# A change to a kernel

A Trainium2 kernel in Tile. Each change is traced through the code before it is run; then its result is given, and at the end why.

## The inputs

From the reference program:

~~~python
D_MODEL = 2048
BATCH = 1
SEQ = 256
DEPTH = 1
CTX_LEN = 256
GRID_W = 64
Q_BLOCK = 128
ROPE_THETA = 10000.0
EPS = 1e-6
ADA_CHUNKS = 6
A_HEADS = 16
A_KV_HEADS = 4
A_HEAD_DIM = 128
B_HEADS = 8
B_HEAD_DIM = 64
B_V_DIM = 2 * B_HEAD_DIM
A_Q = A_HEADS * A_HEAD_DIM
A_KV = A_KV_HEADS * A_HEAD_DIM
B_QK = B_HEADS * 2 * B_HEAD_DIM
B_V = B_HEADS * B_V_DIM
KV_WIDTH = 2 * A_KV + B_QK + B_V
IN_WIDTH = KV_WIDTH + A_Q + B_QK + 2 * D_MODEL
D_FF = -(-8 * D_MODEL // (3 * 256)) * 256
kernel_name = "hybrid_gqa_diffattn_prefix_dit_block"
_drawn_inputs = setup_inputs
def setup_inputs(seed: int = 0) -> dict:
    key = jax.random.key(seed)
    ks = jax.random.split(key, 24)
    f32 = jnp.float32
    L = DEPTH
    def w(k, shape, fan_in, s=1.0):
        return jax.random.normal(k, shape, f32) * (s * fan_in ** -0.5)
    def gain(k, shape):
        return 1.0 + 0.05 * jax.random.normal(k, shape, f32)
    return {
        'x': jax.random.normal(ks[0], (BATCH, SEQ, D_MODEL), f32),
        'c': jax.random.normal(ks[1], (BATCH, D_MODEL), f32),
        'ctx': jax.random.normal(ks[2], (BATCH, CTX_LEN, D_MODEL), f32),
        'c_ctx': jax.random.normal(ks[3], (D_MODEL,), f32),
        'w_ada': w(ks[4], (L, D_MODEL, ADA_CHUNKS * D_MODEL), D_MODEL, 0.5),
        'b_ada': 0.02 * jax.random.normal(ks[5], (L, ADA_CHUNKS * D_MODEL), f32),
        'norm1_g': gain(ks[6], (L, D_MODEL)),
        'w_in': w(ks[7], (L, D_MODEL, IN_WIDTH), D_MODEL),
        'q_norm_a': gain(ks[8], (L, A_HEAD_DIM)),
        'k_norm_a': gain(ks[9], (L, A_HEAD_DIM)),
        'q_norm_b': gain(ks[10], (L, B_HEAD_DIM)),
        'k_norm_b': gain(ks[11], (L, B_HEAD_DIM)),
        'lam_q1': 0.1 * jax.random.normal(ks[12], (L, B_HEAD_DIM), f32),
        'lam_k1': 0.1 * jax.random.normal(ks[13], (L, B_HEAD_DIM), f32),
        'lam_q2': 0.1 * jax.random.normal(ks[14], (L, B_HEAD_DIM), f32),
        'lam_k2': 0.1 * jax.random.normal(ks[15], (L, B_HEAD_DIM), f32),
        'subln_g': gain(ks[16], (L, B_V_DIM)),
        'w_br_a': w(ks[17], (L, A_Q, D_MODEL), A_Q),
        'w_br_b': w(ks[18], (L, B_V, D_MODEL), B_V),
        'w_out': w(ks[19], (L, D_MODEL, D_MODEL), D_MODEL),
        'norm2_g': gain(ks[20], (L, D_MODEL)),
        'w_ff_gate': w(ks[21], (L, D_MODEL, D_FF), D_MODEL),
        'w_ff_up': w(ks[22], (L, D_MODEL, D_FF), D_MODEL),
        'w_ff_down': w(ks[23], (L, D_FF, D_MODEL), D_FF),
    }
def setup_inputs(seed=0):
    import zlib
    import numpy as np
    out = dict(_drawn_inputs(seed))
    spreads = {}
    factors = {'norm1_g': 8.0,
     'q_norm_a': 8.0,
     'k_norm_a': 8.0,
     'q_norm_b': 8.0,
     'k_norm_b': 8.0,
     'lam_q1': 8.0,
     'lam_k1': 4.166,
     'lam_q2': 64.0,
     'lam_k2': 8.0,
     'subln_g': 7.505,
     'norm2_g': 3.681}
    for name, (base, spread) in spreads.items():
        noise = np.random.default_rng([zlib.crc32(name.encode()), seed]).standard_normal(out[name].shape)
        drawn = base * np.exp(spread * noise) if base else spread * noise
        out[name] = __import__('jax').numpy.asarray(drawn.astype(out[name].dtype))
    for name, factor in factors.items():
        out[name] = (out[name] * factor).astype(out[name].dtype)
    return out
~~~

## The kernel

This version passes the check below. Parts that the changes do not touch are left out, as marked.

~~~python
import math
from contextlib import ExitStack
import numpy as np
import concourse.bass as bass
import concourse.tile as tile
from concourse import mybir
from concourse._compat import with_exitstack
from concourse.masks import make_identity
F32 = mybir.dt.float32
F32R = mybir.dt.float32r
AF = mybir.ActivationFunctionType
ALU = mybir.AluOpType
AX = mybir.AxisListType
P = 128
D = 2048
NKT = D // P
SEQ = 256
CTX = 256
GRID_W = 64
ROPE_THETA = 10000.0
EPS = 1e-6
AH, AKV, AD = 16, 4, 128
BH, BD, BV = 8, 64, 128
KVW = 3072
# ... lines 25 to 28 left out
DFF = 5632
LAM_INIT = 0.8 - 0.6 * math.exp(-0.3 * 0)
CG = 512
WK = 2
WRAW = 7
BIG = 15
WHI = 3
WLO = 3
TURN = 3
TURN2 = 5
STEPS = ((0, 1), (1, 1), (2, 2), (4, 4), (8, 4), (12, 4))
@with_exitstack
def hybrid_block(ctx: ExitStack, tc: tile.TileContext, t: dict, out: bass.AP):
    nc = tc.nc
    big = ctx.enter_context(tc.tile_pool(name="big", bufs=BIG))
    wp = ctx.enter_context(tc.tile_pool(name="wp", bufs=3))
    tab = ctx.enter_context(tc.tile_pool(name="tab", bufs=1))
    scr = ctx.enter_context(tc.tile_pool(name="scr", bufs=2))
    sm = ctx.enter_context(tc.tile_pool(name="sm", bufs=4))
    dram = ctx.enter_context(tc.tile_pool(name="dram", bufs=1, space=bass.MemoryType.DRAM))
    psum = ctx.enter_context(tc.tile_pool(name="psum", bufs=2, space=bass.MemoryType.PSUM))
    def big_tile(name, dt=F32):
        return big.tile([P, 2048], dt, tag="big", name=name)
    def mm_ps(name="mm"):
        return psum.tile([P, CG], F32, tag="mm", bufs=4, name=name)
    def tp_ps(name="tp"):
        return psum.tile([P, CG], F32, tag="tp", bufs=2, name=name)
    def s_ps(name="s"):
        return psum.tile([P, CG], F32, tag="s", bufs=2, name=name)
    def scratch(name, n=CG, dt=F32, tag="scr", bufs=3):
        return scr.tile([P, n], dt, tag=tag, bufs=bufs, name=name)
    def small(name, n):
        return sm.tile([P, n], F32, tag=f"sm{n}", name=name)
    ident = tab.tile([P, P], F32, name="ident")
    make_identity(nc, ident)
    neghalf = tab.tile([P, 8], F32, name="neghalf")
    nc.gpsimd.memset(neghalf, -0.5)
    ones = tab.tile([P, 32], F32, name="ones")
# ... lines 67 to 69 left out
    head = scratch("head", P)[0:80, :]
# ... lines 71 to 73 left out
    sums = tab.tile([P, 24], F32, name="sums")
    ssq, r_tok = sums[:, 0:20].rearrange("p (i q) -> p i q", i=4), sums[:, 20:24]
    nc.gpsimd.memset(sums, EPS)
    tok_in = [big_tile(f"tok{q}").rearrange("p (i c) -> p i c", i=4) for q in range(4)]
    def load_tokens(src, i):
        for q in range(4):
            nc.sync.dma_start(out=tok_in[q][:, i, :], in_=src[0, i % 2 * P:(i % 2 + 1) * P, q * CG:(q + 1) * CG])
# ... lines 81 to 84 left out
    vt = tab.tile([P, 80], F32, name="vt")
# ... lines 86 to 89 left out
    last_pow = []
    def rstd_of(ss, n, dim, name, by=1.0):
        r = small(name, n)
        nc.vector.tensor_scalar(out=r, in0=ss, scalar1=by / dim, scalar2=EPS * by, op0=ALU.mult, op1=ALU.add)
        last_pow.append(nc.gpsimd.tensor_tensor(out=r, in0=r, in1=neghalf[:, 0:n], op=ALU.pow))
        return r
# ... lines 96 to 106 left out
        last_pow.append(nc.gpsimd.tensor_tensor(out=r, in0=r, in1=neghalf[:, 0:1], op=ALU.pow))
        return r
    def row_scale(i, r):
        xt = tok_in[0][:, i, 0:P]
        nc.vector.tensor_scalar(out=xt, in0=xt, scalar1=r, scalar2=None, op0=ALU.mult)
    r_of = []
    def spread_rstd():
        r_all = big_tile("r_all")[:, 0:4 * P].rearrange("p (i c) -> p i c", i=4)
        r_of.append(r_all)
        diag = scratch("diag")
        nc.vector.tensor_tensor(out=diag.rearrange("p (i c) -> p i c", i=4), in0=ident.unsqueeze(1).to_broadcast([P, 4, P]),
                                in1=r_tok.unsqueeze(2).to_broadcast([P, 4, P]), op=ALU.mult)
        ps = tp_ps("r_all")
        for g in range(4):
            nc.tensor.matmul(ps[32 * g:32 * g + 32, :], lhsT=ones, rhs=diag, start=True, stop=True)
        nc.scalar.copy(out=r_all, in_=ps.rearrange("p (i c) -> p i c", i=4))
    tok_t = {}
    def load_turned(q):
        tok_t[q] = big_tile(f"tok_t{q}").rearrange("p (i k c) -> p i k c", i=4, c=P)
        k0 = 1 if q == 0 else 0
        for i, nm in ((2, "x_t"), (0, "ctx_t")):
            nc.sync.dma_start(out=tok_t[q][:, i:i + 2, k0:], in_=t[nm][q].rearrange("p i (k c) -> p i k c", c=P)[:, :, k0:])
    def small_loads():
        kept = tab.tile([P, BV + AD + BD], F32, name="kept")
        nc.sync.dma_start(out=kept, in_=t["kept"].partition_broadcast(P).rearrange("p l d -> p (l d)"))
        used = scratch("used", 4 * BD + AD + BD, tag="p", bufs=4)
        nc.sync.dma_start(out=used, in_=t["used"].partition_broadcast(P).rearrange("p l d -> p (l d)"))
        turns_in = scratch("cs", 2 * AD + 2 * BD, tag="p", bufs=4)
        nc.sync.dma_start(out=turns_in, in_=t["rope"])
        lamv = used[:, 0:4 * BD].rearrange("p (i c) -> p i c", i=4)
        gains = {"ka": kept[:, BV:BV + AD], "kb": kept[:, BV + AD:], "qa": used[:, 4 * BD:4 * BD + AD], "qb": used[:, 4 * BD + AD:]}
        cosin = {"a": turns_in[:, 0:2 * AD].rearrange("p (i w c) -> p i w c", i=2, w=2),
                 "b": turns_in[:, 2 * AD:].rearrange("p (i w c) -> p i w c", i=2, w=2)}
        return lamv, kept[:, 0:BV], gains, cosin
    rope = {}
    neglam = sums[:, 8:9]
    def tables():
        for br, hd in (("a", AD), ("b", BD)):
            half = hd // 2
            for qk in ("q", "k"):
                g, tb = gains[qk + br], tab.tile([P, 2, 2, hd], F32, name=f"rp_{qk}{br}")
                for i in range(2):
                    for w in range(2):
                        for h in range(2):
                            nc.gpsimd.tensor_tensor(out=tb[:, i, w, h * half:(h + 1) * half], in0=cosin[br][:, i, w, :],
                                                    in1=g[:, h * half:(h + 1) * half], op=ALU.mult)
                rope[qk + br] = tb
    def lambdas():
        nc.vector.tensor_scalar(out=gsub, in0=gsub, scalar1=1.0 - LAM_INIT, scalar2=None, op0=ALU.mult)
        nc.vector.tensor_tensor(out=lamv[:, 0:2, :], in0=lamv[:, 0:2, :], in1=lamv[:, 2:4, :], op=ALU.mult)
        lam = small("lam", 2)
        nc.vector.tensor_reduce(out=lam, in_=lamv[:, 0:2, :], axis=AX.X, op=ALU.add)
        nc.scalar.activation(out=lam, in_=lam, func=AF.Exp)
        nc.vector.tensor_tensor(out=neglam, in0=lam[:, 1:2], in1=lam[:, 0:1], op=ALU.subtract)
        nc.vector.tensor_scalar(out=neglam, in0=neglam, scalar1=-LAM_INIT, scalar2=None, op0=ALU.add)
    last_hi, last_lo = [], []
    def load_raw(r0, c0, n=2):
        raw = wp.tile([P, WK, CG], F32, tag="wraw", bufs=WRAW, name="wraw")
        nc.sync.dma_start(out=raw[:, 0:n], in_=w_in[r0:r0 + P, c0:c0 + n * CG].rearrange("p (k c) -> p k c", c=CG))
        return raw
    def load_pair(r0, c0):
        return split_w(load_raw(r0, c0), WK)
    def load_w(src, r0, c0, nk=WK, in_big=False):
        raw = wp.tile([P, WK, CG], F32, tag="wraw", bufs=WRAW, name="wraw")
        nc.sync.dma_start(out=raw[:, 0:nk], in_=src[r0:r0 + nk * P, c0:c0 + CG].rearrange("(k p) c -> p k c", p=P))
        return split_w(raw, nk, in_big)
    def split_w(raw, nk, in_big=False, by=None):
        if in_big:
            both = big_tile("wbig", F32R).rearrange("p (h k c) -> p h k c", h=2, c=CG)
            hi, lo = both[:, 0], both[:, 1]
        else:
            hi = wp.tile([P, WK, CG], F32R, tag="whi", bufs=WHI, name="whi")
            lo = wp.tile([P, WK, CG], F32R, tag="wlo", bufs=WLO, name="wlo")
        last_hi.append(nc.scalar.copy(out=hi[:, 0:nk], in_=raw[:, 0:nk]))
        last_lo.append((by or nc.vector).tensor_tensor(out=lo[:, 0:nk], in0=raw[:, 0:nk], in1=hi[:, 0:nk].bitcast(F32), op=ALU.subtract))
        return hi, lo
    def mm3(ps, ah, al, wh, wl, first, last, skip=False):
        nc.tensor.matmul(ps, lhsT=ah, rhs=wh, start=first, stop=False, skip_group_check=skip)
        nc.tensor.matmul(ps, lhsT=ah, rhs=wl, start=False, stop=False, skip_group_check=skip)
        return nc.tensor.matmul(ps, lhsT=al, rhs=wh, start=False, stop=last, skip_group_check=skip)
    def split(hi, lo, src):
        nc.scalar.copy(out=hi, in_=src)
        nc.vector.tensor_tensor(out=lo, in0=src, in1=hi.bitcast(F32), op=ALU.subtract)
    class Parts:
        def __init__(self, name, nkt):
            self.name, self.nkt, self.tiles = name, nkt, {}
        def tile4(self, g):
            if g not in self.tiles:
                self.tiles[g] = big_tile(f"{self.name}{g}", F32R).rearrange("p (h k c) -> p h k c", h=2, c=SEQ)
            return self.tiles[g]
        def at(self, kt, c0=0, n=SEQ):
            v = self.tile4(kt // 4)
            return v[:, 0, kt % 4, c0:c0 + n], v[:, 1, kt % 4, c0:c0 + n]
        def four(self, g, c0=0, n=SEQ):
            v = self.tile4(g)
            return v[:, 0, :, c0:c0 + n], v[:, 1, :, c0:c0 + n]
    w_in = t["w_in"][0]
    w_ada = t["w_ada"][0]
    xT = Parts("xT", NKT)
    acc = {}
    for nm, n in (("ka", 1), ("va", 1), ("kb", 2), ("vb", 2)):
        acc[nm] = [big_tile(f"{nm}{i}") for i in range(n)]
    kv_of = [("ka", 0), ("va", 0), ("kb", 0), ("kb", 1), ("vb", 0), ("vb", 1)]
    def ada_cond(k0, nk):
        ncol = nk * P
        kk = 2 * CG // ncol
        n0 = k0 * P * 2 * D // (P * 2 * CG)
        mod = []
        for part in range(2):
            aps = s_ps("ada")
            held = []
            for q in range(0, NKT, kk):
                wt = wp.tile([P, 2 * CG], F32, tag="wraw", bufs=WRAW, name="wada").rearrange("p (k c) -> p k c", c=ncol)
                nc.sync.dma_start(out=wt, in_=t["ada_t"][n0].rearrange("p (k c) -> p k c", c=ncol))
                n0 += 1
                held += [(q + j, wt[:, j, :]) for j in range(kk)]
                last = q + kk == NKT
                if len(held) < 4 * kk and not last:
                    continue
                for k, rhs in held:
# ... lines 227 to 251 left out
    cT_of = {}
    def modulated(k0, nk):
        shift, scale = cond_of[k0]
        cT = big_tile("cT", F32R).rearrange("p (h k c) -> p h k c", h=2, c=CTX)
# ... lines 256 to 272 left out
    def keep_busy(n):
        idle = mm_ps("idle")
        with tc.issue_after(last_pe[0].ins):
            for _ in range(n):
                nc.tensor.transpose(out=idle[:, 0:P], in_=ident, identity=ident)
    def mod_first(tok):
        k0, nk = steps[0]
        shift, scale = cond_of[k0]
        w, c0 = (0, (tok - 2) * P) if tok >= 2 else (1, tok * P)
# ... lines 282 to 287 left out
        hi, lo = [v[:, x, 0, c0:c0 + P] for x in range(2)]
# ... lines 289 to 291 left out
        last_first.append(nc.vector.tensor_tensor(out=lo, in0=hx, in1=hi.bitcast(F32), op=ALU.subtract))
        firsts[tok] = hi, lo
    def kv_first(tok, cgs):
        hi, lo = firsts[tok]
        ps = {cg: mm_ps() for cg in cgs}
        for cg in cgs:
# ... lines 298 to 300 left out
        for cg in cgs:
            last_pe[0] = nc.tensor.matmul(ps[cg], lhsT=lo, rhs=ws0[cg][0], start=False, stop=True)
        for cg in cgs:
# ... lines 304 to 309 left out
    paired = {}
    def kv_group(k0, nk, cg, first=False):
        nm, idx = kv_of[cg]
        toks = (2, 3, 0, 1)
        ps = {}
        for tok in toks:
            ps[tok] = mm_ps()
        by = 1 if first else WK
        order = [(j, tok) for jj in range(0, nk, by) for tok in toks for j in range(jj, min(jj + by, nk))]
        wt = {}
        for n, (j, tok) in enumerate(order):
            if j // WK not in wt:
                if nk > 1:
                    wt[j // WK] = load_w(w_in, (k0 + j) * P, cg * CG, WK)
                else:
                    if cg % 2 == 0:
                        two = load_pair(k0 * P, cg * CG) if cg else load_w(w_in, k0 * P, 0, 1)
                        paired.update({cg + x: [h[:, x:x + 1] for h in two] for x in range(2)})
                    wt[0] = paired[cg]
            wh, wl = wt[j // WK]
            if tok >= 2:
                ah, al = xT.at(k0 + j, (tok - 2) * P, P)
            else:
                s0 = max(k for k in cT_of if k <= k0 + j)
                ah, al = [cT_of[s0][:, x, k0 + j - s0, tok * P:(tok + 1) * P] for x in range(2)]
            mm3(ps[tok], ah, al, wh[:, j % WK], wl[:, j % WK], j == 0, j == nk - 1)
            if j == nk - 1:
                dst = acc[nm][idx][:, tok * CG:(tok + 1) * CG]
                if first:
                    nc.scalar.copy(out=dst, in_=ps[tok])
                else:
                    nc.vector.tensor_tensor(out=dst, in0=ps[tok], in1=dst, op=ALU.add)
            if (n + 1) % (4 if first else 8) == 0 and n + 1 < len(order):
                yield None
        yield None
    def ada_pieces(a, chunk):
        for kt, hf in [(kt, hf) for kt in range(NKT) for hf in range(2)]:
            wt = wp.tile([P, 1024], F32, tag="wraw", bufs=WRAW, name="wada2")
            nc.sync.dma_start(out=wt, in_=w_ada[kt * P:(kt + 1) * P, chunk * D + hf * 1024: chunk * D + (hf + 1) * 1024])
            dst = a[:, hf * 1024:(hf + 1) * 1024]
            yield None
            with tc.issue_after(last_lo[-1].ins):
                if kt == 0:
                    nc.vector.tensor_scalar(out=dst, in0=wt, scalar1=sc[:, 0, 0:1], scalar2=None, op0=ALU.mult)
                else:
                    nc.vector.scalar_tensor_tensor(out=dst, in0=wt, scalar=sc[:, 0, kt:kt + 1], in1=dst, op0=ALU.mult, op1=ALU.add)
    row_d = dram.tile([4, 4, CG], F32, name="row_d")
    def rows_of(src, name):
        r = scratch(name)
        for g in range(4):
            nc.gpsimd.dma_start(out=r[32 * g:32 * g + 32, :],
                                in_=src[:, g * CG:(g + 1) * CG].partition_broadcast(32).rearrange("p l d -> p (l d)"))
        return r
    def ada_row(a, chunk, i, gain=None):
        sb = rows_of(t["b_ada"][:, chunk * D:(chunk + 1) * D], "adac_sb")
        ps = s_ps("adac")
        for g in range(4):
            nc.tensor.matmul(ps[32 * g:32 * g + 32, :], lhsT=ones, rhs=a[:, g * CG:(g + 1) * CG], start=True, stop=True)
        nc.vector.tensor_tensor(out=sb, in0=ps, in1=sb, op=ALU.add)
        if gain is not None:
            gr = rows_of(gain, "adac_g")
            nc.vector.scalar_tensor_tensor(out=sb, in0=sb, scalar=1.0, in1=gr, op0=ALU.add, op1=ALU.mult)
        nc.gpsimd.dma_start(out=row_d[i], in_=sb.rearrange("(g m) c -> g m c", m=32)[:, 0, :])
    def ada_everywhere(name, i):
        a = big_tile(name)
        nc.gpsimd.dma_start(out=a, in_=row_d[i].rearrange("(l g) c -> l (g c)", l=1).partition_broadcast(P).rearrange("p l d -> p (l d)"))
        return a
    def norm_rope(src, br, qk, tok):
        hd = AD if br == "a" else BD
        nh = CG // hd
        half = hd // 2
        sq = scratch("sq", tag="sq", bufs=2)
        nc.scalar.activation(out=sq, in_=src, func=AF.Square)
        ss = small("ss", nh)
        nc.vector.tensor_reduce(out=ss, in_=sq.rearrange("p (h d) -> p h d", d=hd), axis=AX.X, op=ALU.add)
        r = rstd_of(ss, nh, hd, "rstd", hd if qk == "q" else 1.0)
        s3 = src.rearrange("p (h d) -> p h d", d=hd)
        o = scratch("nr", tag="nr", bufs=2)
        o3 = o.rearrange("p (h d) -> p h d", d=hd)
        if tok is None:
            nc.vector.tensor_tensor(out=o3, in0=s3, in1=gains["k" + br].unsqueeze(1).to_broadcast([P, nh, hd]), op=ALU.mult)
        else:
            tb = rope[qk + br]
            nc.vector.tensor_tensor(out=o3, in0=s3, in1=tb[:, tok, 0, :].unsqueeze(1).to_broadcast([P, nh, hd]), op=ALU.mult)
            b3 = sq.rearrange("p (h d) -> p h d", d=hd)
            nc.vector.tensor_tensor(out=b3, in0=s3, in1=tb[:, tok, 1, :].unsqueeze(1).to_broadcast([P, nh, hd]), op=ALU.mult)
            nc.vector.tensor_tensor(out=o3[:, :, 0:half], in0=o3[:, :, 0:half], in1=b3[:, :, half:hd], op=ALU.subtract)
            nc.vector.tensor_tensor(out=o3[:, :, half:hd], in0=o3[:, :, half:hd], in1=b3[:, :, 0:half], op=ALU.add)
        nc.vector.tensor_tensor(out=o3, in0=o3, in1=r.unsqueeze(2).to_broadcast([P, nh, hd]), op=ALU.mult)
        return o
    kT = {}
    def keys(br, idx):
        kT[br, idx] = [big_tile(f"k{br}T{idx}", F32R).rearrange("p (h k) -> p h k", h=4) for _ in range(2)]
        held = None
        for tok in (0, 1, 2, 3, None):
            if tok is not None:
                o = norm_rope(acc["k" + br][idx][:, tok * CG:(tok + 1) * CG], br, "k", None if tok < 2 else tok - 2)
            if held:
# ... lines 408 to 411 left out
                dst = [k[:, :, h_tok * P:(h_tok + 1) * P] for k in kT[br, idx]]
                src = tp.rearrange("p (h q) -> p h q", h=4)
                split(*dst, src)
            held = None if tok is None else (o, tok)
            yield None
    v_a = []
    def values_a():
        va = acc["va"][0]
        hi, lo = big_tile("vah", F32R), big_tile("val", F32R)
        v_a.extend(v.rearrange("p (t c) -> p t c", c=CG) for v in (hi, lo))
        for tok in range(4):
            sl = slice(tok * CG, (tok + 1) * CG)
            split(hi[:, sl], lo[:, sl], va[:, sl])
            yield None
    a_done = []
    def keys_a():
        yield from keys("a", 0)
        yield from values_a()
        a_done.append(True)
    def take(gen, n):
        for _ in range(n):
            if next(gen, gen) is gen:
                return
    def drain(gen):
        for _ in gen:
            pass
    def ada_later():
        for i, (chunk, gain) in enumerate(((2, None), (4, t["norm2_g"]), (3, None))):
            a = big_tile(f"ada{chunk}")
            yield from ada_pieces(a, chunk)
            ada_row(a, chunk, i, gain)
    late = []
    def after(n, fn):
        late.append([n, fn])
    def tick():
        for e in list(late):
            e[0] -= 1
            if e[0] <= 0:
                late.remove(e)
                e[1]()
    def flush():
        while late:
            late.pop(0)[1]()
    BATCH = ((), (1, 4), (0, 1, 2, 3), (0, 1, 2, 3), (0, 1, 2, 3), ())
    steps = STEPS
    drain(ada_cond(*steps[0]))
    ws0 = {}
    def hold(cg, by=None):
        n = 2 if cg else 1
        wh, wl = split_w(raws[cg], n, by=by)
        for j in range(n):
            ws0[cg + j] = wh[:, j], wl[:, j]
    raws = {}
    for tok in (2, 3, 0, 1):
        load_tokens(t["x"] if tok >= 2 else t["ctx"], tok)
        if tok == 2:
            for cg in (2, 4):
                raws[cg] = load_raw(0, cg * CG)
            with tc.issue_after(last_asb[-1].ins):
                hold(2)
        elif tok == 3:
            raws[0] = load_raw(0, 0, 1)
    for tok, todo in ((2, ((2, (2, 3)), (2, (4, 5)))), (3, ((3, (2, 3)), (3, (4, 5)), (2, (0,)), (3, (0,)))),
# ... lines 475 to 482 left out
        if tok >= 2:
            with tc.issue_after(first_hi[-1].ins):
                hold(*((4, nc.gpsimd) if tok == 2 else (0,)))
        for of in todo:
            kv_first(*of)
    group_1 = kv_group(0, 2, 1, True)
    next(group_1)
    load_turned(0)
    spread_rstd()
    drain(ada_cond(*steps[1]))
    drain(modulated(*steps[1]))
    later = ada_later()
    later_keys = iter(())
    for si, (k0, nk) in enumerate(steps):
        if si == 0:
            continue
# ... lines 499 to 505 left out
        if si == 4:
            with tc.issue_after(last_lo[-1].ins):
                lambdas()
            tables()
        if last:
            later_keys = keys("b", 0)
        for n, cg in enumerate((1, 2, 3, 0, 4, 5) if si == 1 else (2, 3, 0, 4, 5, 1)):
            for half, _ in enumerate(group_1 if si == 1 and cg == 1 else kv_group(k0, nk, cg)):
                if half == 0 and n in BATCH[si]:
                    take(nxt, 1)
                if si == 3 and n >= 4:
                    take(later, 2)
                elif si > 3:
                    take(later, 1)
                if last and n > 0:
                    take(later_keys, 1)
            if n >= 4:
                drain(nxt)
                take(mod, 2)
        drain(mod)
    def project(src, hl, nkt, c0, evac, kt0=0, side=None, head=1, tail=1, hook=None, halves=False):
        ps = [mm_ps() for _ in range(2)]
        nt = nkt // WK
        order = [(i, tk) for i in range(nt) for tk in range(2)]
        order[:2 * head] = [(i, tk) for tk in range(2) for i in range(head)]
        order[-2 * tail:] = [(i, tk) for tk in range(2) for i in range(nt - tail, nt)]
        wt = {}
        for n, (i, tk) in enumerate(order):
            if i not in wt:
                wt[i] = load_w(src, i * WK * P, c0, in_big=WHI <= i < head or nt - tail <= i < nt - WHI)
            wh, wl = wt[i]
            cols = (slice(0, CG),)
            if halves and n + 1 == len(order):
                cols = (slice(0, CG // 2), slice(CG // 2, CG))
            for c in cols:
                for j in range(WK):
                    k = i * WK + j
                    ah, al = hl.at(kt0 + k, tk * P, P)
                    mm3(ps[tk][:, c], ah, al, wh[:, j, c], wl[:, j, c], k == 0, k == nkt - 1, c.start > 0)
                if len(cols) > 1:
                    evac(tk, ps[tk], c)
            if len(cols) == 1 and i == nt - 1 and (tail > 1 or tk == 1):
                for x in ([tk] if tail > 1 else range(2)):
                    evac(x, ps[x])
            if hook:
                hook(i, tk)
            if n % 2:
                tick()
                if side:
                    side()
                yield None
    oT = Parts("oT", AH + BH)
    o_tiles = {}
    def o_raw(h, n=1):
        if h // 8 not in o_tiles:
            o_tiles[h // 8] = big_tile(f"o{h // 8}")
        return o_tiles[h // 8][:, h % 8 * SEQ:(h % 8 + n) * SEQ]
    def o_parts(g):
        hi, lo = oT.four(g)
        split(hi, lo, o_raw(g * 4, 4).rearrange("p (k c) -> p k c", k=4))
    def softmax(sp):
        mx = small("mx", 1)
        nc.vector.tensor_reduce(out=mx, in_=sp, axis=AX.X, op=ALU.max, negate=True)
        p = scratch("p", tag="p", bufs=4)
        rs = small("rs", 1)
        nc.scalar.activation(out=p, in_=sp, func=AF.Exp, bias=mx, accum_out=rs)
        nc.vector.reciprocal(out=rs, in_=rs)
        return p, rs
    def q_evac(qT, br):
        def f(tk, ps):
            o = norm_rope(ps, br, "q", tk)
            def turn():
                tp = tp_ps("qtp")
                for h in range(4):
                    nc.tensor.transpose(out=tp[:, h * P:(h + 1) * P], in_=o[:, h * P:(h + 1) * P], identity=ident)
                src = tp.rearrange("p (h q) -> p h q", h=4)
                split(qT[:, 0, :, tk * P:(tk + 1) * P], qT[:, 1, :, tk * P:(tk + 1) * P], src)
            after(5 + tk, turn)
        return f
    q_of = {}
    def q_group(br, grp):
        qT = big_tile("qT", F32R).rearrange("p (h k c) -> p h k c", h=2, c=SEQ)
        q_of[br, grp] = qT
        return project(w_in, xT, NKT, (QA0 if br == "a" else QB0) + grp * CG, q_evac(qT, br), side=side_work)
# ... lines 590 to 603 left out
        tk = u % 2
# ... lines 605 to 647 left out
        tk = u % 2
# ... lines 649 to 660 left out
        nc.scalar.copy(out=o_raw(AH + grp * 4 + hh)[:, tk * P:(tk + 1) * P], in_=tp[:, 0:P])
    def unit(br, u):
        return (u // 4, u % 4) if br == "a" else (u // 8, u // 2 % 4)
    gate_d = dram.tile([2, 2, P, D], F32, name="gate_d")
    prod_d = dram.tile([2, P, D], F32, name="prod_d")
    def to_dram(dst, cg):
        def f(tk, ps):
            g = scratch("gate")
            nc.scalar.copy(out=g, in_=ps)
            nc.gpsimd.dma_start(out=dst[tk, :, cg * CG:(cg + 1) * CG], in_=g)
        return f
# ... lines 672 to 674 left out
    def side_work():
        if next(chores[-1], chores[-1]) is chores[-1] and not quiet:
            turns[0] += 1
            take(later, 1 if turns[0] % (3 if a_done else 2) else 0)
# ... lines 679 to 706 left out
    def on():
        for w in list(work):
            if next(w, w) is w:
                work.remove(w)
# ... lines 711 to 738 left out
    for _ in fill:
        on()
    w_bra, w_out = t["w_br_a"][0], t["w_out"][0]
    mT = Parts("mT", NKT)
    for cg in range(4):
        m, gs = [], []
        def load_gated():
            for tk in range(2):
                m.append(scratch(f"m{tk}"))
                nc.gpsimd.dma_start(out=m[tk], in_=prod_d[tk, :, cg * CG:(cg + 1) * CG])
                yield None
                for w in (1, 0):
                    g = scratch("gin", tag="p", bufs=4)
                    nc.gpsimd.dma_start(out=g, in_=gate_d[w, tk, :, cg * CG:(cg + 1) * CG])
                    yield None
                    with tc.issue_after(last_hi[-1].ins):
                        nc.scalar.activation(out=g, in_=g, func=AF.Sigmoid)
                    if w == 1:
                        with tc.issue_after(last_lo[-1].ins):
                            nc.vector.tensor_tensor(out=m[tk], in0=m[tk], in1=g, op=ALU.mult)
                gs.append(g)
        def gated(tk, ps):
            g = gs[tk]
            nc.vector.tensor_tensor(out=g, in0=ps, in1=g, op=ALU.mult)
            nc.vector.tensor_tensor(out=m[tk], in0=m[tk], in1=g, op=ALU.add)
            after(2 + tk, turn(tk))
        def turn(tk, cg=cg, m=m):
            def f():
                tp = tp_ps("mtp")
                for j in range(4):
                    nc.tensor.transpose(out=tp[:, j * P:(j + 1) * P], in_=m[tk][:, j * P:(j + 1) * P], identity=ident)
                hi, lo = mT.four(cg, tk * P, P)
                split(hi, lo, tp.rearrange("p (h q) -> p h q", h=4))
            return f
        gates = load_gated()
        for k, _ in enumerate(project(w_bra, oT, AH, cg * CG, gated)):
            if k > 3:
                take(later, 1)
            if cg == 0 and k < 4:
                on()
                if k == 3:
                    assert not work
                    o_parts(3)
            take(gates, 1)
    drain(later)
    a2, s_all, b_all = [ada_everywhere(nm, i) for i, nm in enumerate(("a2", "s_all", "b_all"))]
    xn = [big_tile(f"xn{i}") for i in range(2)]
    ssx = [sums[:, 0:4], sums[:, 4:8]]
    x2_d = dram.tile([2, P, D], F32, name="x2_d")
    def out_evac(cg):
        def f(tk, ps):
            xr = scratch("xr", tag="p", bufs=4)
            nc.gpsimd.dma_start(out=xr, in_=t["x"][0, tk * P:(tk + 1) * P, cg * CG:(cg + 1) * CG])
            y = xn[tk][:, cg * CG:(cg + 1) * CG]
            nc.vector.tensor_tensor(out=y, in0=ps, in1=a2[:, cg * CG:(cg + 1) * CG], op=ALU.mult)
            nc.vector.tensor_tensor(out=y, in0=y, in1=xr, op=ALU.add)
            junk = scratch("junk_x")
            nc.scalar.activation(out=junk, in_=y, func=AF.Square, accum_out=ssx[tk][:, cg:cg + 1])
            nc.gpsimd.dma_start(out=x2_d[tk, :, cg * CG:(cg + 1) * CG], in_=y)
            if cg == 3:
                scaled(tk, 3)
        return f
    hT = Parts("hT", NKT)
    rows = {}
    def scaled(tk, q):
        y = xn[tk][:, q * CG:(q + 1) * CG]
        rows[tk, q] = scratch("z") if q == 3 else y
        nc.vector.tensor_tensor(out=rows[tk, q], in0=y, in1=s_all[:, q * CG:(q + 1) * CG], op=ALU.mult)
    def norm2(tk):
        ss = small("ssx_s", 1)
        nc.vector.tensor_reduce(out=ss, in_=ssx[tk], axis=AX.X, op=ALU.add)
        r = rstd_of(ss, 1, D, "rstd2")
        for q in range(4):
            h = rows[tk, q]
            nc.vector.scalar_tensor_tensor(out=h, in0=h, scalar=r, in1=b_all[:, q * CG:(q + 1) * CG], op0=ALU.mult, op1=ALU.add)
        yield None
        for q in range(4):
            tp = tp_ps("htp") if q % 2 == 0 else s_ps("htp")
            for j in range(4):
                nc.tensor.transpose(out=tp[:, j * P:(j + 1) * P], in_=rows[tk, q][:, j * P:(j + 1) * P], identity=ident)
            hi, lo = hT.four(q, tk * P, P)
            split(hi, lo, tp.rearrange("p (h q) -> p h q", h=4))
            yield None
    norm2_of = [norm2(tk) for tk in range(2)]
    def tail_hook(i, tk):
        j = i - (NKT // WK - TURN2)
        if j == TURN2 - 1:
            take(norm2_of[tk], 1)
        if tk == 1 and j >= TURN2 - 2:
            take(norm2_of[0], 2)
    def head_hook(i, tk):
        if tk == 0 and TURN2 - 2 <= i < TURN2:
            take(norm2_of[1], 2)
    for cg in range(4):
        gen = project(w_out, mT, NKT, cg * CG, out_evac(cg), **(dict(tail=TURN2, hook=tail_hook) if cg == 3 else {}))
        if cg == 3:
            next(gen)
            for q in range(3):
                for tk in range(2):
                    scaled(tk, q)
        drain(gen)
    w_g, w_u, w_d = t["w_ff_gate"][0], t["w_ff_up"][0], t["w_ff_down"][0]
    NFT = DFF // P
    fT = Parts("fT", NFT)
    turn_d = dram.tile([2 * (DFF // CG), P, CG], F32, name="turn_d")
    def turned(src, dst_hi, dst_lo, cg, tk):
        part = scratch("fpart", tag="nr", bufs=2)
        nc.vector.transpose(out=part, in_=src)
        whole = scratch("fturn", tag="sq", bufs=2)
        held = turn_d[2 * cg + tk]
        nc.gpsimd.dma_start(out=held, in_=part)
        blocks = held.rearrange("(a i) (k b j) -> b i k a j", a=4, k=4, b=4)
        for b in range(4):
            nc.gpsimd.dma_start(out=whole[32 * b:32 * b + 32].rearrange("p (k a j) -> p k a j", k=4, a=4), in_=blocks[b])
        after(10 + 2 * tk, lambda: split(dst_hi, dst_lo, whole.rearrange("p (k q) -> p k q", k=4)))
    for cg in range(DFF // CG):
        if cg == 2:
            a5 = big_tile("ada5")
            a5_gen = ada_pieces(a5, 5)
        act = [scratch(f"act{tk}") for tk in range(2)]
        def g_evac(tk, ps):
            nc.scalar.activation(out=act[tk], in_=ps, func=AF.Silu)
        def u_evac(tk, ps):
            nc.vector.tensor_tensor(out=act[tk], in0=ps, in1=act[tk], op=ALU.mult)
            turned(act[tk], *fT.four(cg, tk * P, P), cg, tk)
        drain(project(w_g, hT, NKT, cg * CG, g_evac, **(dict(head=TURN2, hook=head_hook) if cg == 0 else {})))
        if cg > 1:
            take(a5_gen, 2)
        drain(project(w_u, hT, NKT, cg * CG, u_evac))
        if cg > 1:
            take(a5_gen, 2)
    drain(a5_gen)
    ada_row(a5, 5, 3)
    a5 = ada_everywhere("a5", 3)
    for cg in range(4):
        xr = {}
        def d_evac(tk, ps, c=slice(0, CG)):
            if tk not in xr:
                xr[tk] = scratch("xr2", tag="p", bufs=4)
                nc.gpsimd.dma_start(out=xr[tk], in_=x2_d[tk, :, cg * CG:(cg + 1) * CG])
            y = scratch("y")[:, c]
            c0, c1 = cg * CG + c.start, cg * CG + c.stop
            nc.vector.tensor_tensor(out=y, in0=ps[:, c], in1=a5[:, c0:c1], op=ALU.mult)
            nc.vector.tensor_tensor(out=y, in0=y, in1=xr[tk][:, c], op=ALU.add)
            (nc.sync if cg == 3 else nc.gpsimd).dma_start(out=out[0, tk * P:(tk + 1) * P, c0:c1], in_=y)
        drain(project(w_d, fT, NFT, cg * CG, d_evac, tail=TURN if cg == 3 else 1, halves=cg == 3))
_INS = ["x", "c", "ctx", "c_ctx", "w_ada", "b_ada", "norm1_g", "w_in", "q_norm_a", "k_norm_a", "q_norm_b", "k_norm_b",
        "lam_q1", "lam_k1", "lam_q2", "lam_k2", "subln_g", "w_br_a", "w_br_b", "w_out", "norm2_g",
        "w_ff_gate", "w_ff_up", "w_ff_down"]
def _rope_table(head_dim):
    n = head_dim // 4
    f = (np.float32(ROPE_THETA) ** (-np.arange(n, dtype=np.float32) / np.float32(n))).astype(np.float32)
    rows = SEQ // GRID_W
    row = np.repeat(np.arange(rows, dtype=np.float32), GRID_W)
    col = np.tile(np.arange(GRID_W, dtype=np.float32), rows)
    ang = np.concatenate([row[:, None] * f, col[:, None] * f], axis=-1).astype(np.float32)
    return np.stack([np.cos(ang), np.sin(ang)], axis=1).astype(np.float32)
def kernel(**inputs):
    import concourse.bacc as bacc
    from concourse.bass_utils import run_bass_kernel_spmd
    nc = bacc.Bacc("TRN2", target_bir_lowering=False, num_devices=1)
    arrays, t = {}, {}
    given = {n: np.ascontiguousarray(inputs[n]) for n in _INS}
    for nm in ("x", "ctx"):
        turned = given[nm].reshape(2, P, NKT // 4, 4, P).transpose(2, 4, 0, 3, 1)
        given[nm + "_t"] = np.ascontiguousarray(turned).reshape(4, P, 2, CG)
    rope = [_rope_table(hd).reshape(2, P, hd).transpose(1, 0, 2).reshape(P, 2 * hd) for hd in (AD, BD)]
    given["rope"] = np.ascontiguousarray(np.concatenate(rope, axis=1))
    given["head"] = np.concatenate([given[nm].reshape(-1, P) for nm in ("c", "c_ctx")]
                                   + [given["b_ada"][0, 0:2 * D].reshape(-1, P), given["norm1_g"][0].reshape(-1, P)])
    given["kept"] = np.concatenate([given[nm][0] for nm in ("subln_g", "k_norm_a", "k_norm_b")])[None]
    given["used"] = np.concatenate([given[nm][0] for nm in ("lam_q1", "lam_q2", "lam_k1", "lam_k2", "q_norm_a", "q_norm_b")])[None]
    cond = given["w_ada"][0, :, 0:2 * D].reshape(NKT, P, 2, D)
    pieces = []
    for k0, nk in STEPS:
        kk = 8 // nk
        part = cond[:, :, :, k0 * P:(k0 + nk) * P].reshape(NKT // kk, kk, P, 2, nk * P)
        pieces.append(part.transpose(3, 0, 2, 1, 4).reshape(2 * NKT // kk, P, 2 * CG))
    given["ada_t"] = np.ascontiguousarray(np.concatenate(pieces))
    for name, a in given.items():
        arrays[f"in_{name}_dram"] = a
        t[name] = nc.dram_tensor(f"in_{name}_dram", a.shape, mybir.dt.from_np(a.dtype), kind="ExternalInput").ap()
    out = nc.dram_tensor("out_0_dram", (1, SEQ, D), F32, kind="ExternalOutput").ap()
    with tile.TileContext(nc) as tc:
        hybrid_block(tc, t, out)
    r = run_bass_kernel_spmd(nc, [arrays], core_ids=[0])
    return r.results[0]["out_0_dram"]
~~~

## The check

Each version is built for the chip and then run in the instruction-level simulator with its race detector on. The run must end, and the outputs must be finite and agree with the reference within bounds. A version can fail by a data race, a semaphore race, a deadlock, NaN or inf, wrong values, a read of memory that it has not written, or a refusal by the build. The simulator fills memory that was never written with NaN and refuses most reads of bytes that still belong to an earlier tile. Tile gives a tile its slot at its first write; tiles of one tag take their slots in the order in which the code first writes them, while other ready work may be reordered; a deadlock over slots is found when the kernel is built. The race detector takes semaphore waits and drains, with what follows from them, as order. Queue order serves between TensorE's matmuls and transposes, except in the row-tile case below; on another engine it does not order a compute instruction's write after an earlier compute instruction's read, whatever the distance. It also counts as data races, when nothing orders them, two engines on one PSUM bank and 32-partition quadrant, reads included; two matmuls from different row tiles of one tiling mode into one bank and quadrant; and two Pool instructions in which different Q7 cores both read or both write the same 16 partitions, the cores being counted from each operand's start partition. A wait on an engine's compute instruction covers its earlier compute instructions. Most reads of SBUF or PSUM bytes last written under another tensor's name are refused, padding included.

## Change 1, to the kernel above

~~~diff
--- before.py
+++ after.py
@@ -1,5 +1,5 @@
 import math
-from contextlib import ExitStack
+from contextlib import ExitStack, nullcontext
 import numpy as np
 import concourse.bass as bass
 import concourse.tile as tile
@@ -170,15 +170,17 @@
         raw = wp.tile([P, WK, CG], F32, tag="wraw", bufs=WRAW, name="wraw")
         nc.sync.dma_start(out=raw[:, 0:nk], in_=src[r0:r0 + nk * P, c0:c0 + CG].rearrange("(k p) c -> p k c", p=P))
         return split_w(raw, nk, in_big)
-    def split_w(raw, nk, in_big=False, by=None):
+    def split_w(raw, nk, in_big=False, by=None, late=False):
         if in_big:
             both = big_tile("wbig", F32R).rearrange("p (h k c) -> p h k c", h=2, c=CG)
             hi, lo = both[:, 0], both[:, 1]
         else:
             hi = wp.tile([P, WK, CG], F32R, tag="whi", bufs=WHI, name="whi")
             lo = wp.tile([P, WK, CG], F32R, tag="wlo", bufs=WLO, name="wlo")
-        last_hi.append(nc.scalar.copy(out=hi[:, 0:nk], in_=raw[:, 0:nk]))
-        last_lo.append((by or nc.vector).tensor_tensor(out=lo[:, 0:nk], in0=raw[:, 0:nk], in1=hi[:, 0:nk].bitcast(F32), op=ALU.subtract))
+        with tc.issue_after(last_hi[-1].ins) if late else nullcontext():
+            last_hi.append(nc.scalar.copy(out=hi[:, 0:nk], in_=raw[:, 0:nk]))
+        with tc.issue_after(last_lo[-1].ins) if late else nullcontext():
+            last_lo.append((by or nc.vector).tensor_tensor(out=lo[:, 0:nk], in0=raw[:, 0:nk], in1=hi[:, 0:nk].bitcast(F32), op=ALU.subtract))
         return hi, lo
     def mm3(ps, ah, al, wh, wl, first, last, skip=False):
         nc.tensor.matmul(ps, lhsT=ah, rhs=wh, start=first, stop=False, skip_group_check=skip)
@@ -354,20 +356,16 @@
                 else:
                     nc.vector.scalar_tensor_tensor(out=dst, in0=wt, scalar=sc[:, 0, kt:kt + 1], in1=dst, op0=ALU.mult, op1=ALU.add)
     row_d = dram.tile([4, 4, CG], F32, name="row_d")
-    def rows_of(src, name):
+    def rows_of(n, name):
         r = scratch(name)
-        for g in range(4):
-            nc.gpsimd.dma_start(out=r[32 * g:32 * g + 32, :],
-                                in_=src[:, g * CG:(g + 1) * CG].partition_broadcast(32).rearrange("p l d -> p (l d)"))
+        nc.gpsimd.dma_start(out=r, in_=t["rows"][n])
         return r
-    def ada_row(a, chunk, i, gain=None):
-        sb = rows_of(t["b_ada"][:, chunk * D:(chunk + 1) * D], "adac_sb")
+    def ada_row(a, i, sb, gr=None):
         ps = s_ps("adac")
         for g in range(4):
             nc.tensor.matmul(ps[32 * g:32 * g + 32, :], lhsT=ones, rhs=a[:, g * CG:(g + 1) * CG], start=True, stop=True)
         nc.vector.tensor_tensor(out=sb, in0=ps, in1=sb, op=ALU.add)
-        if gain is not None:
-            gr = rows_of(gain, "adac_g")
+        if gr is not None:
             nc.vector.scalar_tensor_tensor(out=sb, in0=sb, scalar=1.0, in1=gr, op0=ALU.add, op1=ALU.mult)
         nc.gpsimd.dma_start(out=row_d[i], in_=sb.rearrange("(g m) c -> g m c", m=32)[:, 0, :])
     def ada_everywhere(name, i):
@@ -436,10 +434,16 @@
         for _ in gen:
             pass
     def ada_later():
-        for i, (chunk, gain) in enumerate(((2, None), (4, t["norm2_g"]), (3, None))):
+        for i, chunk in enumerate((2, 4, 3)):
             a = big_tile(f"ada{chunk}")
-            yield from ada_pieces(a, chunk)
-            ada_row(a, chunk, i, gain)
+            rows = []
+            for n, _ in enumerate(ada_pieces(a, chunk)):
+                if n == 2 * NKT - 3:
+                    rows.append(rows_of(i, "adac_sb"))
+                if n == 2 * NKT - 2 and chunk == 4:
+                    rows.append(rows_of(4, "adac_g"))
+                yield None
+            ada_row(a, i, *rows)
     late = []
     def after(n, fn):
         late.append([n, fn])
@@ -523,16 +527,17 @@
                 drain(nxt)
                 take(mod, 2)
         drain(mod)
-    def project(src, hl, nkt, c0, evac, kt0=0, side=None, head=1, tail=1, hook=None, halves=False):
+    def project(src, hl, nkt, c0, evac, kt0=0, side=None, head=1, tail=1, hook=None, in_big=(), wt=None, halves=False):
         ps = [mm_ps() for _ in range(2)]
         nt = nkt // WK
         order = [(i, tk) for i in range(nt) for tk in range(2)]
         order[:2 * head] = [(i, tk) for tk in range(2) for i in range(head)]
-        order[-2 * tail:] = [(i, tk) for tk in range(2) for i in range(nt - tail, nt)]
-        wt = {}
+        if tail > 1:
+            order[-2 * tail:] = [(i, tk) for tk in range(2) for i in range(nt - tail, nt)]
+        wt = {} if wt is None else wt
         for n, (i, tk) in enumerate(order):
             if i not in wt:
-                wt[i] = load_w(src, i * WK * P, c0, in_big=WHI <= i < head or nt - tail <= i < nt - WHI)
+                wt[i] = load_w(src, i * WK * P, c0, in_big=i in in_big)
             wh, wl = wt[i]
             cols = (slice(0, CG),)
             if halves and n + 1 == len(order):
@@ -781,16 +786,23 @@
                     o_parts(3)
             take(gates, 1)
     drain(later)
-    a2, s_all, b_all = [ada_everywhere(nm, i) for i, nm in enumerate(("a2", "s_all", "b_all"))]
+    b_all = ada_everywhere("b_all", 2)
     xn = [big_tile(f"xn{i}") for i in range(2)]
     ssx = [sums[:, 0:4], sums[:, 4:8]]
     x2_d = dram.tile([2, P, D], F32, name="x2_d")
+    def row_piece(name, i, cg):
+        r = scratch(name, tag="p", bufs=4)
+        nc.gpsimd.dma_start(out=r, in_=row_d[i, cg:cg + 1, :].partition_broadcast(P).rearrange("p l d -> p (l d)"))
+        return r
+    s_of = {}
     def out_evac(cg):
+        a2 = row_piece("a2", 0, cg)
+        s_of[cg] = row_piece("s2", 1, cg)
         def f(tk, ps):
             xr = scratch("xr", tag="p", bufs=4)
             nc.gpsimd.dma_start(out=xr, in_=t["x"][0, tk * P:(tk + 1) * P, cg * CG:(cg + 1) * CG])
             y = xn[tk][:, cg * CG:(cg + 1) * CG]
-            nc.vector.tensor_tensor(out=y, in0=ps, in1=a2[:, cg * CG:(cg + 1) * CG], op=ALU.mult)
+            nc.vector.tensor_tensor(out=y, in0=ps, in1=a2, op=ALU.mult)
             nc.vector.tensor_tensor(out=y, in0=y, in1=xr, op=ALU.add)
             junk = scratch("junk_x")
             nc.scalar.activation(out=junk, in_=y, func=AF.Square, accum_out=ssx[tk][:, cg:cg + 1])
@@ -803,7 +815,7 @@
     def scaled(tk, q):
         y = xn[tk][:, q * CG:(q + 1) * CG]
         rows[tk, q] = scratch("z") if q == 3 else y
-        nc.vector.tensor_tensor(out=rows[tk, q], in0=y, in1=s_all[:, q * CG:(q + 1) * CG], op=ALU.mult)
+        nc.vector.tensor_tensor(out=rows[tk, q], in0=y, in1=s_of[q], op=ALU.mult)
     def norm2(tk):
         ss = small("ssx_s", 1)
         nc.vector.tensor_reduce(out=ss, in_=ssx[tk], axis=AX.X, op=ALU.add)
@@ -820,24 +832,28 @@
             split(hi, lo, tp.rearrange("p (h q) -> p h q", h=4))
             yield None
     norm2_of = [norm2(tk) for tk in range(2)]
+    w_g, w_u, w_d = t["w_ff_gate"][0], t["w_ff_up"][0], t["w_ff_down"][0]
+    first_w = {}
     def tail_hook(i, tk):
-        j = i - (NKT // WK - TURN2)
-        if j == TURN2 - 1:
+        if i == NKT // WK - 1:
+            if tk == 0:
+                for x in range(3):
+                    raw = wp.tile([P, WK, CG], F32, tag="wraw", bufs=WRAW, name="wraw")
+                    nc.sync.dma_start(out=raw, in_=w_g[x * WK * P:(x + 1) * WK * P, 0:CG].rearrange("(k p) c -> p k c", p=P))
+                    first_w[x] = split_w(raw, WK, True, late=True)
             take(norm2_of[tk], 1)
-        if tk == 1 and j >= TURN2 - 2:
+        if tk == 1 and i >= NKT // WK - 2:
             take(norm2_of[0], 2)
     def head_hook(i, tk):
-        if tk == 0 and TURN2 - 2 <= i < TURN2:
+        if tk == 0 and i >= NKT // WK - 2:
             take(norm2_of[1], 2)
     for cg in range(4):
-        gen = project(w_out, mT, NKT, cg * CG, out_evac(cg), **(dict(tail=TURN2, hook=tail_hook) if cg == 3 else {}))
-        if cg == 3:
-            next(gen)
-            for q in range(3):
-                for tk in range(2):
-                    scaled(tk, q)
+        gen = project(w_out, mT, NKT, cg * CG, out_evac(cg), **(dict(tail=TURN2, hook=tail_hook, in_big=(6, 7)) if cg == 3 else {}))
+        next(gen)
+        if cg:
+            for tk in range(2):
+                scaled(tk, cg - 1)
         drain(gen)
-    w_g, w_u, w_d = t["w_ff_gate"][0], t["w_ff_up"][0], t["w_ff_down"][0]
     NFT = DFF // P
     fT = Parts("fT", NFT)
     turn_d = dram.tile([2 * (DFF // CG), P, CG], F32, name="turn_d")
@@ -861,14 +877,16 @@
         def u_evac(tk, ps):
             nc.vector.tensor_tensor(out=act[tk], in0=ps, in1=act[tk], op=ALU.mult)
             turned(act[tk], *fT.four(cg, tk * P, P), cg, tk)
-        drain(project(w_g, hT, NKT, cg * CG, g_evac, **(dict(head=TURN2, hook=head_hook) if cg == 0 else {})))
+        if cg == DFF // CG - 1:
+            sb5 = rows_of(3, "adac_sb")
+        drain(project(w_g, hT, NKT, cg * CG, g_evac, **(dict(head=NKT // WK, hook=head_hook, in_big=(6, 7), wt=first_w) if cg == 0 else {})))
         if cg > 1:
             take(a5_gen, 2)
         drain(project(w_u, hT, NKT, cg * CG, u_evac))
         if cg > 1:
             take(a5_gen, 2)
     drain(a5_gen)
-    ada_row(a5, 5, 3)
+    ada_row(a5, 3, sb5)
     a5 = ada_everywhere("a5", 3)
     for cg in range(4):
         xr = {}
@@ -908,6 +926,8 @@
                                    + [given["b_ada"][0, 0:2 * D].reshape(-1, P), given["norm1_g"][0].reshape(-1, P)])
     given["kept"] = np.concatenate([given[nm][0] for nm in ("subln_g", "k_norm_a", "k_norm_b")])[None]
     given["used"] = np.concatenate([given[nm][0] for nm in ("lam_q1", "lam_q2", "lam_k1", "lam_k2", "q_norm_a", "q_norm_b")])[None]
+    rows = [given["b_ada"][0, n * D:(n + 1) * D] for n in (2, 4, 3, 5)] + [given["norm2_g"][0]]
+    given["rows"] = np.stack([np.repeat(r.reshape(4, CG), 32, axis=0) for r in rows])
     cond = given["w_ada"][0, :, 0:2 * D].reshape(NKT, P, 2, D)
     pieces = []
     for k0, nk in STEPS:
~~~

### Trace

1. Hunks in order.
 - `nullcontext` import.
 - `split_w` gains `late`, with optional ordering edges on the hi copy and lo subtract.
 - `rows_of` becomes one DMA of `t["rows"][n]`; `ada_row` takes ready tiles (tag "scr", 3 slots).
 - `ada_later` loads its rows at pieces 29 and 30.
 - `project`: explicit `in_big`, optional `wt`, guarded tail reorder.
 - `a2`/`s_all` leave tag "big" (15 slots) and become 512-wide pieces in tag "p" (4 slots).
 - `scaled` reads `s_of[q]`.
 - `tail_hook` preloads three w_g pairs into "big"; `head_hook` moves to i>=6.
 - `scaled` for group cg-1 runs after the first yield of group cg.
 - w_g group 0 uses `head=8`; `sb5` is loaded at cg 10.
 - The host builds `rows`.

2. Host rows. `r.reshape(4, CG)` repeated 32 times gives [128,512], with partition 32g+m holding columns g*512 onward. That is the layout the four old broadcasts made. The list order (2,4,3,5) then norm2_g matches `rows_of(i)` for chunks 2,4,3, `rows_of(4)` for the gain and `rows_of(3)` for chunk 5. `given["rows"]` is set before `for name, a in given.items()`, so it becomes a DRAM input. Values agree.

3. `split_w`. The conditional picks `nullcontext()` when `late` is false, so `last_hi[-1]` is not evaluated on an empty list at the first call. With `late`, the edge joins scalar to scalar and vector to vector, each toward an older instruction, so these edges form no cycle.

4. `ada_later`. `ada_pieces` yields 32 times, n=0..31; the row loads come at 29 and, for chunk 4, 30. `enumerate` ends only after piece 31's multiply, then `ada_row` runs on a complete `a`. The local `rows` list does not disturb the later dict `rows`.

5. Does holding `sb` (and `gr`) longer exhaust "scr"? The worst printed neighbour is the gated loop with `m0` and `m1`. Previous m's: `after(2+tk)` is set at n=15, whose own tick counts one; the turns fall at ticks n=1 and n=3 of the next project, ahead of the new `m1` at k=3. For chunk 2 or 3: sb + m0 + m1 = 3, which fits.
 For chunk 4, if its rows land here, sb + gr + m0 fill three and `m1` waits for `ada_row`. What `ada_row` needs is pieces 30 and 31, a matmul and a row_d DMA; pieces are tied only to `last_lo`, a weight split. None of those needs `m1`, and ready work may pass the blocked load. A delay, then, not a cycle. Takes in the omitted filler lines cannot be counted.

6. `project` reorder. With `tail=1`, the omitted assignment wrote (7,0),(7,1), already there for head=1. With head=8 all of tk 0 precedes all of tk 1, and the guard keeps that. Evacuation with tail 1 fires at (7,1) for both tokens, when both banks are finished. With the old formula, `tail=TURN=3` gave an empty range 19..18 of 22 pairs, equal to the new `()`.

7. Weight slots, w_out cg 3. Order: (0,0),(0,1) to (2,1), then (3..7,0), then (3..7,1). Pairs 3,4,5 sit in the three whi/wlo slots, 6 and 7 in big; all five survive to tk 1. W_g cg 0: pairs 0,1,2 come from `first_w` in big, 3,4,5 take whi as w_out's 3,4,5 finish at tk 1, and 6,7 go to big. No fourth whi tile is asked for before pair 3's second use. These fit exactly.

8. "big" count. At the w_out tail: b_all 1, xn 2, mT 4, wbig 2, first_w 3, hT 4 would be 16 against 15. Do all live together? mT tile 0 covers k 0..3, pairs 0 and 1, whose last read is (1,1), long before the first hT write at (6,1). So the top is 15, and it falls further: mT tile 1 (pairs 2,3) is done after (3,1). Hence no wait that depends on itself. During w_g: b_all 1, xn 2, hT 4, first_w 3, its own two, plus two departing w_out pairs is 14.

9. norm2 schedule. `norm2(0)` has five yields: one at (7,0), two at (6,1), two at (7,1), so hT's tk 0 half is written in full before w_g (0,0). `norm2(1)`: one at (7,1) after `evac(1)`, since evac precedes hook; two at w_g (6,0), two at (7,0). W_g's first tk 1 read is (0,1), after (7,0). Every hT byte has its writer first. Transposes use tags tp and s, so with four mm banks the eight banks are unchanged.

10. "p" slots. cg 0 writes a2, s2, xr, xr: four. cg 1 writes a2, s2 while s2 of cg 0 lives: three; `scaled(tk, 0)` after `next(gen)` reads and frees it, then two xr fit. `scaled` needs only y and earlier DMAs, nothing behind the new loads. For cg 3, `scaled(tk,3)` in the evacuation reads `s_of[3]`, set when `out_evac(3)` was called. The in-place write of y follows the x2_d DMA and Square that read it, an order Tile tracks.

11. `row_piece` shape. `row_d[i, cg:cg+1, :]` is [1,512], broadcast to [128,1,512] and flattened: column group cg, as the old slice. row_d was written in `ada_row`, finished in code by `drain(later)`. This DMA touches DRAM and SBUF only; the Trainium skill bars DMA only from PSUM here.

12. "scr" at the end. z0, junk, z1 make three; z1's transposes at w_g (7,0) precede act writes at (7,1). At cg 10, sb5 + act0 + act1 is three, and the previous acts are consumed by `nc.vector.transpose` beforehand. `ada_row(a5, 3, sb5)` then reads a row loaded under that same tile.

13. Weighing. Nothing traced fails. The riskiest access is hT's allocation beside `first_w`, closed by mT tile 0 ending at (1,1). What remains is the long hold of sb and gr against unprinted "scr" users, with deadlock as the alternative. Forecast: the version passes.

Verdict before the run: it passes the check (chance of passing: 81 in 100).

### Result

The version passed the check.

## Why change 1 passed

A near version read memory that it had not written, or went out of bounds:

~~~text
RuntimeError: Attempt to read data for sbuf tensor hT0_8658 (id: 1489) accessed memory that's potentially conflicting with
  - oT1_6680 (line 51, id: 1142)
~~~

From that version to this one:

~~~diff
--- before.py
+++ after.py
@@ -880,5 +880,5 @@
         if cg == DFF // CG - 1:
             sb5 = rows_of(3, "adac_sb")
-        drain(project(w_g, hT, NKT, cg * CG, g_evac, **(dict(head=TURN2, hook=head_hook) if cg == 0 else {})))
+        drain(project(w_g, hT, NKT, cg * CG, g_evac, **(dict(head=NKT // WK, hook=head_hook, in_big=(6, 7), wt=first_w) if cg == 0 else {})))
         if cg > 1:
             take(a5_gen, 2)
~~~

The riskiest spot is the token-1 half of `hT`, written by `norm2(1)` while the first `w_g` projection is already reading `hT`. `head_hook` now takes its steps only when `tk == 0 and i >= NKT // WK - 2`: two column groups `q` at (6,0), two at (7,0). The line that keeps this right is `head=NKT // WK`, which is 8 and puts all eight tk 0 pairs before (0,1), so every token-1 write precedes its first read in code order.

The near version kept `head=TURN2`, which is 5, with the moved hook. Its order is (0..4,0), (0..4,1), (5,0), (5,1), (6,0) and so on. The matmul at (0,1) then reads `hT0` columns 128 to 255 before any instruction writes them. The message fits: a read of `hT0_8658` met bytes still belonging to `oT1_6680`, an earlier tile in that slot. That (0,1) is the read is likely; the message names no instruction. The kernel before the change also used `head=TURN2`, but there the hook fired at `TURN2 - 2 <= i < TURN2`, pairs 3 and 4 of tk 0, ahead of (0,1).

The rule, that for most reads a tile's bytes must be written under its own name first, comes from the check and the message.

On a chip. No chip run of this version is shown, and a pass in the simulator leaves that open.

The trace in hindsight. The forecast was right. Step 9 decided it: its count of yields and "W_g's first tk 1 read is (0,1), after (7,0)" hold for `head` 8; the near version leaves the yields as they are and breaks that order. Step 8 is false in "the top is 15": in code order the peak, at the (7,0) hook, is `b_all` 1, `xn` 2, `mT` 3, `wbig` 2 and `first_w` 3, which is 11. Its 14 for w_g is too high as well: by then `b_all`, the first `xn` tile and both w_out pairs have had their last reads, so the peak at w_g (7,0) is `xn` 1, `hT` 4, `first_w` 3 and its own two, which is 10. Step 13 named `hT` allocation the riskiest access, where the near run broke the write order of step 9. Step 5 rests partly on the left-out filler lines; the pass settles its open doubt over deadlock on "scr".

To carry over. When a hook that writes half of a tile is moved to later trips of a loop, list the new trip order and check that the first read of that half comes after the last hook; here the hook's trips and `head` had to change together.
